# A change to a kernel

A Trainium2 kernel in raw Bass. Each change is traced through the code before it is run; then its result is given, and at the end why.

## The inputs

From the reference program:

~~~python
D_MODEL = 1024
BATCH = 1
SEQ = 256
DEPTH = 2
GRID_W = 64
CTX_LEN = 256
HEAD_DIM = 64
A_HEADS = 8
A_KV_HEADS = 2
B_HEADS = 8
NB_KH_MAX = 8
NB_KW = 16
C_HEADS = 16
C_KV_HEADS = 2
C_WINDOW = 128
Q_BLOCK = 128
D_FF = 2816
CONV_W = 3
ROPE_THETA = 10000.0
LN_EPS = 1e-5
RMS_EPS = 1e-6
NEG = -1e30
DN_ALPHA = (2 * DEPTH) ** 0.25
DN_BETA = (8 * DEPTH) ** -0.25
N_EVEN = (DEPTH + 1) // 2
N_ODD = DEPTH // 2
A_Q = A_HEADS * HEAD_DIM
A_KV = A_KV_HEADS * HEAD_DIM
B_W = B_HEADS * HEAD_DIM
EVEN_IN = A_Q + 2 * A_KV + 3 * B_W
EVEN_MIX = A_Q + B_W
C_Q = C_HEADS * HEAD_DIM
C_KV = C_KV_HEADS * HEAD_DIM
ODD_IN = C_Q + 2 * C_KV
ODD_MIX = C_Q
EPS = 1e-6
CONV_CH = 512
CONV_WIDTH = 31
N_HEADS = 8
V_DIM = 2 * HEAD_DIM
QK_W = N_HEADS * 2 * HEAD_DIM
ATTN_W = N_HEADS * V_DIM
ROPE_BASE = 10000.0
POOL_CH = 512
POOL_WINDOWS = (2, 4, 8, 16)
POOL_GROUP = POOL_CH // len(POOL_WINDOWS)
N_BRANCH = 3
D_FF_2 = -(-(8 * D_MODEL) // (3 * 256)) * 256
N_MOD = 6
COL_A = 0
def setup_inputs(seed=0):
    out = dict(first_inputs(seed))
    for name, value in second_inputs(seed + 1).items():
        if name != "x":
            out[name + "_2"] = value
    return out
def setup_inputs(seed=0):
    import zlib
    import numpy as np
    out = dict(_drawn_inputs(seed))
    spreads = {}
    factors = {'ctx': 4.601,
     'ada_b': 5.574,
     'ev_q_gain': 8.0,
     'ev_k_gain': 8.0,
     'ev_rpb': 8.0,
     'od_sink': 8.0,
     'ffn_conv_b': 8.0,
     'g_pre_mix_2': 6.291,
     'g_post_mix_2': 6.661,
     'b_gate_2': 8.0,
     'conv_b_2': 8.0,
     'conv_ln_g_2': 8.0,
     'conv_ln_b_2': 8.0,
     'lam_q1_2': 8.0,
     'lam_k1_2': 8.0,
     'lam_q2_2': 3.695,
     'lam_k2_2': 4.314,
     'subln_g_2': 8.0,
     'g_pre_ffn_2': 5.025,
     'g_post_ffn_2': 7.005}
    for name, (base, spread) in spreads.items():
        noise = np.random.default_rng([zlib.crc32(name.encode()), seed]).standard_normal(out[name].shape)
        drawn = base * np.exp(spread * noise) if base else spread * noise
        out[name] = __import__('jax').numpy.asarray(drawn.astype(out[name].dtype))
    for name, factor in factors.items():
        out[name] = (out[name] * factor).astype(out[name].dtype)
    return out
~~~

## The kernel

This version passes the check below. Parts that the changes do not touch are left out, as marked.

~~~python
from contextlib import ExitStack
import math
import numpy as np
import concourse.bass as bass
from concourse import mybir
F32 = mybir.dt.float32
F32R = mybir.dt.float32r
ALU = mybir.AluOpType
ACT = mybir.ActivationFunctionType
AX_X = mybir.AxisListType.X
P = 128
D = 1024
KC = D // P
S = 256
TOK = 2 * S
TT = TOK // P
HD = 64
# ... lines 18 to 36 left out
    at, out = 0, {}
# ... lines 38 to 41 left out
V1, NV1 = columns([("mod_b", 48), ("ln_g", 16), ("ln_b", 16), ("conv_w", 3 * 2 * FC), ("conv_b", 2 * FC),
                   ("q_gain", 1), ("k_gain", 1), ("sink", 16)])
# ... lines 44 to 54 left out
    def __init__(self, name, groups, tiles, n, emptied, kind="features", halved=True, source=None, first=0, skip=0):
        self.name, self.groups, self.tiles, self.n, self.kind, self.halved = name, groups, tiles, n, kind, halved
        self.emptied = emptied if isinstance(emptied, tuple) else (emptied, emptied)
        self.per = len(tiles)
        self.source, self.first, self.skip = source or name, first, skip
        self.bank = 4 if name.startswith("merge") else 0
        self.packed = name in ("down1_1", "up2_1", "down2_1")
        self.step = 8 if name.startswith("branch") else RING if self.per == 1 else 2
# ... lines 63 to 68 left out
    def modulation(b, l, *parts):
        plan.extend(Linear(f"mod{b}_{l}_{i}", 4, [8] * 4, 2, "vector", "rows", False) for i in parts)
# ... lines 71 to 114 left out
    slab, emptied, last, half = 0, {"scalar": 0, "vector": 0}, {i: None for i in (0, 1, 4, 5)}, 0
    for i, L in enumerate(plan):
        L.next = plan[i + 1] if i + 1 < len(plan) else None
        L.slab0, L.half0 = slab, half
        L.empty0 = dict(emptied)
        L.before = [last[L.bank], last[L.bank + 1]]
# ... lines 121 to 131 left out
    uses, last = [0] * (SPARE + WIDE), [0] * (SPARE + WIDE)
    for first, slots, start, parts, places in ((0, SPARE, 8, ("1_1_0",), [("mix1_0", g, 3) for g in (4, 5, 6)] + [("mix1_0", 7, 2), ("up1_0", 3, 5)]),
                          (0, SPARE, 8, ("2_1_0", "2_1_1"), [("merge_0", g, 1) for g in (5, 6, 7)] +
                           [("out_0", g, 2) for g in (4, 5, 6, 7)] + [("up2_0", 3, 21)]),
                          (SPARE, WIDE, 0, ("2_1_2",), [("branch_1", 3, WIDE), ("up2_1", 3, 2)])):
        slabs = iter([(part, k) for part in parts for k in range(16)])
        slot = first + start
        for name, g, count in places:
# ... lines 140 to 147 left out
def build(nc, T):
# ... lines 149 to 151 left out
    with ctx:
        def sem(name):
            return ctx.enter_context(nc.semaphore(name))
        bank = [ctx.enter_context(nc.psum_tensor(f"bank{i}", [P, 512], F32)) for i in range(8)]
# ... lines 156 to 160 left out
        def view(name, at, words, dt=F32):
# ... lines 162 to 169 left out
        QK_ = view("qk", R_2, 16 * TOK)
        VT_ = view("v_tokens", R_2 + 4 * 16 * TOK, TT * D)
        HF = view("h_space", R_H, KC * TOK)
        LF = view("l_space", R_L, KC * TOK)
        SC_ = view("conv_space", R_C, 8 * TOK)
        TMP_ = sb("tmp", 2 * TOK)
        RS_ = sb("rstd", TOK)
# ... lines 177 to 185 left out
        nsink = sb("minus_sink", 16)
        NS = 32
        smax = sb("smax", NS)
        ssum = sb("ssum", NS)
        srec = sb("srec", NS)
        ssink = sb("ssink", NS)
# ... lines 192 to 195 left out
        CL_ = view("conv_low", R_C, 8 * TOK, F32R)
# ... lines 197 to 199 left out
        X, QK, G, SC = chunks(X_, KC), chunks(QK_, 16), chunks(BIG, 24), chunks(SC_, 8)
        HH, HL, FH, FL, OH = chunks(HH_, KC), chunks(HL_, KC), chunks(FH_, FC), chunks(FL_, FC), chunks(OHL, 16)
        HS, O, CL = chunks(HF, KC), chunks(LF, KC), chunks(CL_, 8)
        CV, PM = SC[:, 0:4, :], SC[:, 4:8, :]
        TMP = chunks(TMP_, 2)
# ... lines 205 to 210 left out
        VT = VT_[:, :].rearrange("p (t d) -> p t d", t=TT)
        MOD = mod[:, :].rearrange("p (k j s) -> p k j s", k=4, s=2)
        MDS = mods[:, :].rearrange("p (l k c s) -> p l k c s", l=2, k=4, s=2)
# ... lines 214 to 216 left out
        PW = S + 2 * POOL_PAD
        PADS = BIG[:, 0:12 * PW]
        PP = PADS[:, 0:8 * PW].rearrange("p (c s n) -> p c s n", c=4, s=2)
# ... lines 220 to 222 left out
        BIAS = BIG[:, 13 * TOK:13 * TOK + 8 * 2 * S].rearrange("p (h q t) -> p h q t", h=8, q=2)
        MASKB = BIG[:, 22 * TOK:22 * TOK + 2 * S].rearrange("p (q t) -> p q t", q=2)
        MASKC = BIG[:, 23 * TOK:23 * TOK + 2 * S].rearrange("p (q t) -> p q t", q=2)
        COS, SIN = con[:, C_COS:C_COS + S], con[:, C_SIN:C_SIN + S]
        ONES, IDENT = con[:, C_ONE:C_ONE + P], con[:, C_ID:C_ID + P]
        def SELECT(q):
# ... lines 229 to 236 stand in the diff
        def vcol(layer, at, n=1):
            return vec[:, bass.ds(at + NV * (layer % 2), n)]
# ... lines 239 to 270 left out
        sc_done, nm_ready, ex_ready, pr_ready = sem("scores_done"), sem("max_ready"), sem("exp_ready"), sem("probs_ready")
        tr_done, pt_ready, pv_done, o_ready = sem("probs_turned"), sem("turned_copied"), sem("pv_done"), sem("o_ready")
# ... lines 273 to 288 left out
            def __init__(self, eng, s):
                self.eng, self.s, self.n = eng, s, 0
            def inc(self, ins):
                ins.then_inc(self.s, 1)
                self.n += 1
                return self.n
            def wait(self, n):
                self.eng.wait_ge(self.s, n)
            def link(self, ins):
                self.wait(self.inc(ins))
# ... lines 299 to 302 left out
            def __init__(self, L, g, u, turn):
                self.L, self.g, self.u, self.turn = L, g, u, turn
# ... lines 305 to 358 left out
        def begin(L, ahead, slabs=range(AHEAD_SLABS)):
            for k in slabs:
# ... lines 361 to 427 stand in the diff
            assert 3 * share["glu"] + 4 * share["p"] + 8 * share["q"] + 16 * share["kv"] + (last + 1) * share["gate"] >= 4 * (CONV_TAPS - 1)
        block = ctx.enter_context(nc.Block())
        @block.sync
        def _(sp):
            sp.dma_start(cvec[:, :], T["cvecs"]).then_inc(cvec_in, 16)
            for k in range(16):
                sp.dma_start(FIRST[:, k * SLAB * P:(k + 1) * SLAB * P],
                             T["w_mod1_0_0"][k // 4, k % 4]).then_inc(first_landed[k], 16)
            sp.dma_start(X[:, 0:2, :], T["x"][:, 0:2, :]).then_inc(x_in[0], 16)
            for L in ORDER:
                w = T["w_" + L.source]
                def load(at):
                    for j in range(L.per):
# ... lines 441 to 453 left out
                        for one in SPARE_LOADS.get((L.name, at.g), ()) if isinstance(at.g, int) else ():
                            _, slot, _, freed = SPARE_ORDER[one]
# ... lines 456 to 468 left out
        def _(pe):
# ... lines 470 to 548 left out
            def mod_slab(name, k):
                L = LIN["mod" + name]
                g, j = divmod(k, L.per)
                at = At(L, g, g % L.step, None)
                pe.wait_ge(*at.landed(j))
                slab = raw[:, at.slot(j):at.slot(j) + SLAB * P].rearrange("p (q n) -> p q n", q=4)
                mod_products(name, k, slab).then_inc(slab_done, 1)
# ... lines 556 to 628 left out
            def values_by_token(name, spaces, beside=None):
                L = LIN[name]
                at, tiles = L.empty0["scalar"], L.n // P
                def extra(g):
                    if g:
                        value_turn(spaces[(g - 1) % 2], at + g, tiles)
                    if beside is not None:
                        beside(g)
# ... lines 637 to 693 stand in the diff
            def coming():
# ... lines 695 to 704 left out
            def stored():
# ... lines 706 to 817 left out
            for l in range(2):
# ... lines 819 to 826 left out
                for i in range(3):
                    linear(f"gate_{l}_{i}", of_h(w), extra=lambda g: conv_norm(8 * i + g, l, w))
                n["pool"] += 4
                linear(f"group_{l}", lambda kc, at: PM[:, at.g, 0:w], [(pool_ready, n["pool"])])
                g4 = LIN[f"group_{l}"]
# ... lines 832 to 838 stand in the diff
                    if g == 0:
                        pe.wait_ge(h_ready, halves)
                        pe.wait_ge(rows_copied, n["rows"] + len(beside))
# ... lines 842 to 845 left out
                    if h > 1:
                        pe.wait_ge(h_ready, halves + h - 1)
# ... lines 848 to 903 left out
        def _(act):
# ... lines 905 to 952 left out
            def mod_copy(name):
                b, space, _ = MODS[name]
                if name == "1_0_0":
                    act.wait_ge(first_rows, 1)
                elif (name, 15) in SPARE_ORDER:
                    act.wait_ge(spare_done, SPARE_ORDER[name, 15][0])
                else:
                    act.wait_ge(slab_done, At(LIN["mod" + name], 3, 1, None).full())
                nc.scalar.copy(space[:, 0:256], bank[b][:, 0:256]).then_inc(rows_copied, 1)
# ... lines 962 to 998 left out
            def high_out(c):
                w = TOK if n["layer"] == 0 else S
                nc.scalar.copy(OH[:, c, 0:w], O[:, c, 0:w]).then_inc(hh_ready, 1)
# ... lines 1002 to 1120 left out
            def first_norm():
# ... lines 1122 to 1127 left out
                def high_normed(c):
# ... lines 1129 to 1133 left out
                    nc.scalar.copy(HH[:, c, :], O[:, c, :]).then_inc(hh_ready, 1)
                for c in range(KC):
                    n["norm"] += 1
                    act.wait_ge(norm_ready, n["norm"])
                    for s in range(1 + c % 2):
                        cols = slice(s * S, s * S + S)
                        ins = nc.scalar.activation(O[:, c, cols], X[:, c, cols], ACT.Identity,
                                                   scale=MDS[:, 0, 2, c, s:s + 1], bias=MDS[:, 0, 3, c, s:s + 1])
                    ins.then_inc(half_ready, 1)
                    if c == 0:
                        high_normed(0)
# ... lines 1145 to 1201 stand in the diff
            nc.scalar.activation(pairs, cvec[:, :].rearrange("p (k s) -> p k s", k=16), ACT.Silu).then_inc(silu_c, 1)
            act.wait_ge(vec_in, 32)
            act.wait_ge(small_ready, 3)
            for l in range(2):
                act.wait_ge(lam_ready, l + 1)
                nc.scalar.activation(small[:, 6 + 2 * l:8 + 2 * l], small[:, 2 + 2 * l:4 + 2 * l], ACT.Exp).then_inc(lam_exp, 1)
            mod_copy("1_0_0")
            for l in range(2):
                w, ns = (TOK, 2) if l == 0 else (S, 1)
                n["layer"] = l
                if l == 0:
                    modulate(0, 0, 0, 0, 2, False, LIN["ev_qk"])
                    def head_norm(g):
# ... lines 1215 to 1219 left out
                        if 0 <= j < 5:
# ... lines 1221 to 1223 left out
                            nc.scalar.activation(RS_[:, :], bank[6 + j % 2][:, :], ACT.Sqrt, scale=1.0 / HD,
                                                 bias=small[:, 1:2]).then_inc(hroot_ready, 1)
# ... lines 1226 to 1228 left out
                else:
                    copies("od_q", lambda at: G[:, at.g + 1, 0:S], lambda g: True, after=seam_od_after, between=seam_od)
                    copies("od_k", lambda at: G[:, at.g, :])
# ... lines 1232 to 1248 stand in the diff
                def ctx_modulated(g):
                    if 1 <= g < 5:
# ... lines 1251 to 1346 left out
            for l in range(2):
# ... lines 1348 to 1361 left out
                def gate(first, i):
                    def one(at):
                        act.wait_ge(slab_done, at.full())
                        nc.scalar.activation(G[:, at.g + first, 0:w], bank[at.u % 2][:, 0:w], ACT.Sigmoid,
                                             bias=vcol(l, at.g + (V2["b_gate"] + first))).then_inc(emptied["scalar"], 1)
# ... lines 1367 to 1379 left out
                def square_out(h):
                    for t in range(w // P):
                        cols = slice(t * P, t * P + P)
                        nc.scalar.activation(QK[:, h, cols], O[:, h, cols], ACT.Square,
                                             accum_out=ssink[:, 4 * h + t:4 * h + t + 1]).then_inc(sub_sq, 1)
# ... lines 1385 to 1389 left out
                def high_branch(first):
                    for c in range(first, first + 4):
                        nc.scalar.copy(HH[:, c, 0:w], SC[:, c, 0:w]).then_inc(hh_ready, 1)
# ... lines 1393 to 1405 stand in the diff
                act.wait_ge(sub_inverse, l + 1)
# ... lines 1407 to 1473 left out
        def _(dve):
# ... lines 1475 to 1680 left out
            def rope(chunk):
# ... lines 1682 to 1685 left out
                own.link(v.tensor_tensor(chunk, chunk, COS, ALU.mult))
                v.tensor_tensor(chunk, chunk, t, ALU.add).then_inc(rope_done, 1)
            def low_out(c):
# ... lines 1689 to 1760 stand in the diff
            quarters = IDENT.rearrange("p (i h g s) -> p i g h s", i=2, h=2, s=2)
# ... lines 1762 to 1766 left out
            v.tensor_scalar(nsink[:, :], vcol(1, V1["sink"], 16), -1.0, None, ALU.mult).then_inc(small_ready, 1)
            v.tensor_scalar(small[:, 13:14], vcol(0, V1["q_gain"]), SCALE, None, ALU.mult).then_inc(small_ready, 1)
# ... lines 1769 to 1779 left out
            for l in range(2):
                w, ns = (TOK, 2) if l == 0 else (S, 1)
                n["layer"] = l
                if l == 0:
# ... lines 1784 to 1798 left out
                    def bias_masked(at):
                        for h in range(2 * at.g, min(2 * at.g + 2, 8)):
                            v.tensor_tensor(BIAS[:, h, :, :], BIAS[:, h, :, :], MASKB, ALU.add).then_inc(bias_ready, 1)
# ... lines 1802 to 1805 left out
                else:
# ... lines 1807 to 1809 left out
                    products("od_q", between=seam_od)
                    n["x"] += KC
                    products("od_k", lambda at: turn_chunks((1, 2)))
# ... lines 1813 to 1819 stand in the diff
                        n["root"] += 1
                        n["stat"] += 1
                        dve.wait_ge(root_ready, n["root"])
                        v.reciprocal(RS_[:, S:TOK], RS_[:, S:TOK]).then_inc(ctx_inverse, 1)
# ... lines 1824 to 2334 left out
        for i, first in enumerate(GATES):
# ... lines 2336 to 2365 left out
        count = np.clip(t + w // 2, 0, S) - np.clip(t - w // 2, 0, S)
# ... lines 2367 to 2371 left out
    first = np.clip(col - 8, 0, GRID_W - 16)
    near = (col[None, :] >= first[:, None]) & (col[None, :] < first[:, None] + 16)
    window = np.abs(t[None, :] - t[:, None]) <= 128
# ... lines 2375 to 2387 left out
~~~

## The check

Each version is built for the chip and then run in the instruction-level simulator with its race detector on. The run must end, and the outputs must be finite and agree with the reference within bounds. A version can fail by a data race, a semaphore race, a deadlock, NaN or inf, wrong values, a read of memory that it has not written, or a refusal by the build. The simulator fills memory that was never written with NaN and refuses most reads of bytes that still belong to an earlier tile.

## Change 1, to the kernel above

~~~diff
--- before.py
+++ after.py
@@ -229,8 +229,9 @@
             return IDENT[:, 32 * q:32 * q + 1].to_broadcast([P, P])
         ROT, HEADS = con[:, C_ROT:C_ROT + P], con[:, C_HEAD:C_HEAD + P]
         PROB = [HS[:, i, :] for i in range(6)]
-        PROBT = [HS[:, 6 + i, :] for i in range(2)]
-        PAIR_PROBT = PROBT + [SC[:, 2 + i, :] for i in range(2)]
+        DIFF_PROBT = [HS[:, 6 + i, :] for i in range(2)] + [RS_[:, :], TMP[:, 1, :]]
+        HEAD_PROB = PROB + [SC[:, i, :] for i in range(2)]
+        HEAD_PROBT = [HS[:, 6 + i, :] for i in range(2)] + [SC[:, 2 + i, :] for i in range(4)] + [TMP[:, i, :] for i in range(2)]
         PAIR_SCORES = [bank[i] for i in (2, 3, 4, 1)]
         DIFF_SCORES = [bank[i] for i in (2, 3, 4, 0)]
         OUTB = bank[7]
@@ -361,67 +362,93 @@
                 ahead((At(L, k // L.per, k // L.per, None), k % L.per))
         def streams(ap, ns):
             return ap.rearrange("p (s n) -> p s n", s=ns)
-        def units_pair(qchunk, kchunk, chunk0, vcols, tiles, mask, sink, shared):
+        def pairs_of_heads(qchunk, kchunk, chunk0, vcols, tiles, mask, sink, shared):
             out = []
             for c in range(8 if sink else 4):
                 for qt in tiles:
                     keys = slice(0, TOK) if qt < 2 else slice(S, TOK)
-                    k0 = keys.start // P
+                    count, k0 = (keys.stop - keys.start) // P, keys.start // P
                     v0 = vcols + (0 if shared else c * P)
                     halves = [slice(HD * i, HD * i + HD) for i in range(2)]
                     out.append(dict(
-                        subs=[(G[rows, qchunk + c, qt * P:(qt + 1) * P], G[rows, kchunk + (0 if shared else c), keys])
-                              for rows in halves],
-                        T=keys.stop - keys.start, diff=False, sink=c if sink else None,
-                        masks=None if qt >= 2 or mask is None else [mask(2 * c + i, qt) for i in range(2)],
-                        v=[[VT[:, k0 + t, v0 + HD * i:v0 + HD * i + HD] for t in range((keys.stop - keys.start) // P)]
-                           for i in range(2)],
-                        rows=halves, out=O[:, chunk0 + c, qt * P:(qt + 1) * P]))
+                        subs=[[(G[rows, qchunk + c, t * P:(t + 1) * P], G[rows, kchunk + (0 if shared else c), keys])
+                               for rows in halves] for t in (qt, qt + 1)],
+                        T=count * P, sink=c if sink else None,
+                        masks=None if qt >= 2 or mask is None else [[mask(2 * c + i, t) for i in range(2)] for t in (qt, qt + 1)],
+                        v=[[VT[:, k0 + t, v0 + HD * i:v0 + HD * i + HD] for t in range(count)] for i in range(2)],
+                        rows=halves, out=O[:, chunk0 + c, qt * P:(qt + 2) * P]))
             return out
-        def units_diff(tiles):
+        def pairs_of_maps(tiles):
             out = []
             for h in range(8):
                 for qt in tiles:
                     keys = slice(0, TOK) if qt < 2 else slice(S, TOK)
-                    k0 = keys.start // P
-                    subs = [(QK[HD * i:HD * i + HD, h, qt * P:(qt + 1) * P], QK[HD * i:HD * i + HD, 8 + h, keys])
-                            for i in range(2)]
-                    out.append(dict(subs=subs, T=keys.stop - keys.start, masks=None, diff=True, sink=None,
-                                    v=[[VT[:, k0 + t, h * P:(h + 1) * P] for t in range((keys.stop - keys.start) // P)]],
-                                    rows=[slice(0, P)], out=O[:, h, qt * P:(qt + 1) * P]))
+                    count, k0 = (keys.stop - keys.start) // P, keys.start // P
+                    out.append(dict(
+                        subs=[[(QK[HD * i:HD * i + HD, h, t * P:(t + 1) * P], QK[HD * i:HD * i + HD, 8 + h, keys])
+                               for i in range(2)] for t in (qt, qt + 1)],
+                        T=count * P, masks=None, sink=None, v=[[VT[:, k0 + t, h * P:(h + 1) * P] for t in range(count)]],
+                        rows=[slice(0, P)], out=O[:, h, qt * P:(qt + 2) * P]))
             return out
+        class Attention:
+            def __init__(self, pairs, diff, beside, ends):
+                self.pairs, self.diff, self.beside, self.ends = pairs, diff, beside, ends
+                self.sets, self.stores = (1, 2) if diff else (2, 1)
+                self.scores = DIFF_SCORES if diff else PAIR_SCORES
+                self.probt = DIFF_PROBT if diff else HEAD_PROBT
+                self.tiles, self.first, self.owner = [], [], []
+                for j, pair in enumerate(pairs):
+                    uses = [(0,), (1,)] if pair["T"] == TOK else [(0, 1)]
+                    self.tiles.append(uses)
+                    self.first.append(len(self.owner))
+                    self.owner += [j] * len(uses)
+                self.count, self.uses = len(pairs), len(self.owner)
+            def prob(self, s, i):
+                if self.diff:
+                    return PROB[s % 2] if i == 0 else PROB[2 + s % 4]
+                return HEAD_PROB[(2 * s + i) % 8]
+            def of(self, j):
+                return [(self.first[j] + k, xs) for k, xs in enumerate(self.tiles[j])]
+            def slabs(self, j):
+                done, start = 0, 0
+                for end in self.ends:
+                    if j < end:
+                        return done + 16 * (j - start) // (end - start)
+                    done, start = done + 16, end
+                return done
+            def copied(self, j):
+                return self.beside[self.ends.index(j)] if j in self.ends else None
+        BESIDE = {"block1": ("1_0_1", "1_0_2", "1_1_1"), "window": ("2_0_0", "1_1_2"),
+                  "diff_0": ("2_0_1", "2_0_2"), "diff_1": ()}
         ATT = {
-            "block1": units_pair(0, 4, 0, 0, range(4), None, False, True) +
-                      units_pair(5, 9, 4, P, range(4), lambda h, qt: BIAS[:, h, qt, :], False, False),
-            "window": units_pair(1, 0, 0, 0, range(2), lambda h, qt: MASKC[:, qt, :], True, True),
-            "diff_0": units_diff(range(4)),
-            "diff_1": units_diff(range(2)),
+            "block1": Attention(pairs_of_heads(0, 4, 0, 0, (0, 2), None, False, True) +
+                                pairs_of_heads(5, 9, 4, P, (0, 2), lambda h, qt: BIAS[:, h, qt, :], False, False),
+                                False, BESIDE["block1"], (5, 10, 15)),
+            "window": Attention(pairs_of_heads(1, 0, 0, 0, (0,), lambda h, qt: MASKC[:, qt, :], True, True),
+                                False, BESIDE["window"], (4, 7)),
+            "diff_0": Attention(pairs_of_maps((0, 2)), True, BESIDE["diff_0"], (7, 14)),
+            "diff_1": Attention(pairs_of_maps((0,)), True, BESIDE["diff_1"], ()),
         }
-        AHEAD = 2
         SUMS = {"down1_1": 0, "up2_1": KC - 2, "down2_1": KC + 2 * FC - 4}
         def side_by_side(at):
             return at.L.packed and not (isinstance(at.g, int) and at.g < 2)
         BY_POOL = (1, 3, 5, 7)
         SEAM_NORMS = {"od": 2 * KC, "up": 3 * KC}
-        MODS = {"2_0_1": (1, TMP[:, 0, :], 7), "2_0_2": (1, TMP[:, 1, :], 6),
+        MODS = {"2_0_1": (1, TMP[:, 0, 0:S], 7), "2_0_2": (1, TMP[:, 0, S:TOK], 6),
                 "1_1_0": (5, SC[:, 7, :], 5), "2_1_1": (5, SC[:, 6, :], 5),
-                "1_0_1": (0, SC[:, 6, :], 5), "1_0_2": (0, SC[:, 7, :], 6), "1_1_1": (0, SC[:, 4, :], 4),
+                "1_0_1": (0, SC[:, 6, 0:S], 5), "1_0_2": (0, SC[:, 7, :], 6), "1_1_1": (0, SC[:, 6, S:TOK], 4),
                 "1_1_2": (0, SC[:, 7, :], 4), "2_0_0": (0, SC[:, 6, :], 6)}
         for name in ("1_0_0", "2_1_0", "2_1_2"):
             MODS[name] = (6, SC[:, 7, :], 6)
-        BESIDE = {"block1": ("1_0_1", "1_0_2", "1_1_1"), "window": ("2_0_0", "1_1_2"),
-                  "diff_0": ("2_0_1", "2_0_2"), "diff_1": ()}
         def columns_of(name):
             return bank[MODS[name][2]][:, 0:32]
-        def mods_until(units, slabs, u):
-            if slabs == 48:
-                return min(2 * u, 16 + u)
-            return min(slabs, u * slabs // (len(units) - (2 if units[0]["diff"] else 0)))
-        BRANCH_FROM = {"diff_0": 30, "diff_1": 2}
-        CHUNKS = {"block1": (4, 0), "window": (2, 0), "diff_0": (4, 0), "diff_1": (2, 0)}
-        def chunk_over(name, u):
-            per, first = CHUNKS[name]
-            return first + u // per - 1 if u >= 0 and u % per == 0 and first + u // per else None
+        BRANCH_FROM = {"diff_0": 15, "diff_1": 1}
+        CHUNKS = {"block1": (2, 6), "window": (1, 4), "diff_0": (2, 6), "diff_1": (1, 5)}
+        def chunks_left(name):
+            return range(CHUNKS[name][1], KC)
+        def chunk_over(name, j):
+            per, last = CHUNKS[name]
+            return j // per if j >= 0 and j % per == per - 1 and j // per < last else None
         TAP_SHARE = [{"glu": 6, "p": 2, "q": 2, "kv": 0, "gate": 5}, {"glu": 4, "p": 2, "q": 3, "kv": 1, "gate": 4}]
         CONV_DONE = [15, 15]
         for share, last in zip(TAP_SHARE, CONV_DONE):
@@ -637,57 +664,71 @@
                 linear(name, of_h(L.n, L.first), extra=extra)
                 value_turn(spaces[(L.groups - 1) % 2], at + L.groups, tiles)
             def attend(name):
-                units, beside = ATT[name], BESIDE[name]
-                diff = units[0]["diff"]
-                sets = 1 if diff else 2
-                banks, probt = (DIFF_SCORES, PROBT) if diff else (PAIR_SCORES, PAIR_PROBT)
-                slabs = 16 * len(beside)
-                j0, u0, t0 = n["sub"], n["unit"], n["turned"]
-                def scores(u):
-                    if u >= 2:
-                        pe.wait_ge(ex_ready, j0 + 2 * u - 2)
-                    for i, (q, k) in enumerate(units[u]["subs"]):
-                        pe.matmul(banks[(2 * u + i) % 4][:, 0:units[u]["T"]], q, k, start=True, stop=True).then_inc(sc_done, 1)
-                def turn(u):
-                    for i in range(sets):
-                        k = sets * u + i
-                        pe.wait_ge(pr_ready, t0 + k + 1)
-                        if k >= 2:
-                            pe.wait_ge(pt_ready, t0 + k - 1)
-                        src = PROB[(2 * u + 2 - sets + i) % 6]
-                        for t in range(units[u]["T"] // P):
-                            ins = pe.transpose(bank[5 + k % 2][:, t * P:(t + 1) * P], src[:, t * P:(t + 1) * P], IDENT)
-                        ins.then_inc(tr_done, 1)
-                def values(u):
-                    pe.wait_ge(pt_ready, t0 + sets * (u + 1))
-                    if u0 + u:
-                        pe.wait_ge(o_ready, u0 + u)
-                    unit = units[u]
-                    last = unit["T"] // P - 1
-                    for t in range(last + 1):
-                        for i, rows in enumerate(unit["rows"]):
-                            p = probt[(sets * u + i) % len(probt)][:, t * P:(t + 1) * P]
-                            if diff:
-                                ins = pe.matmul(OUTB[:, 0:P], p, unit["v"][i][t], start=(t == 0), stop=(t == last))
-                            else:
-                                ins = pe.matmul(OUTB[rows, 0:P], unit["v"][i][t], p, start=(t == 0), stop=(t == last))
+                A = ATT[name]
+                e0, t0, p0, o0 = n["exps"], n["turned"], n["pair"], n["stored"]
+                def scores(j):
+                    pair = A.pairs[j]
+                    w = pair["T"]
+                    for s, tiles in A.of(j):
+                        if s >= 2:
+                            pe.wait_ge(ex_ready, e0 + 2 * s - 2)
+                        for x in tiles:
+                            first = tiles.index(x) * w
+                            for i, (q, k) in enumerate(pair["subs"][x]):
+                                ins = pe.matmul(A.scores[(2 * s + i) % 4][:, first:first + w], q, k, start=True, stop=True)
+                                if x == tiles[-1]:
+                                    ins.then_inc(sc_done, 1)
+                def turn(j):
+                    for s, _ in A.of(j):
+                        for i in range(2 - A.sets, 2):
+                            k = A.sets * s + i - (2 - A.sets)
+                            pe.wait_ge(pr_ready, t0 + k + 1)
+                            if k >= 2:
+                                pe.wait_ge(pt_ready, t0 + k - 1)
+                            src = A.prob(s, i)
+                            for t in range(TT):
+                                ins = pe.transpose(bank[5 + k % 2][:, t * P:(t + 1) * P], src[:, t * P:(t + 1) * P], IDENT)
+                            ins.then_inc(tr_done, 1)
+                def values(j):
+                    pair, uses = A.pairs[j], A.of(j)
+                    pe.wait_ge(pt_ready, t0 + A.sets * (uses[-1][0] + 1))
+                    if o0 + j:
+                        pe.wait_ge(o_ready, o0 + A.stores * j)
+                    last = pair["T"] // P - 1
+                    for s, tiles in uses:
+                        for x in tiles:
+                            cols = slice(x * P, x * P + P)
+                            for t in range(last + 1):
+                                for i, rows in enumerate(pair["rows"]):
+                                    b = tiles.index(x) * (last + 1) + t
+                                    p = A.probt[(A.sets * s + i) % len(A.probt)][:, b * P:(b + 1) * P]
+                                    if A.diff:
+                                        ins = pe.matmul(OUTB[:, cols], p, pair["v"][i][t], start=(t == 0), stop=(t == last))
+                                    else:
+                                        ins = pe.matmul(OUTB[rows, cols], pair["v"][i][t], p, start=(t == 0), stop=(t == last))
                     ins.then_inc(pv_done, 1)
-                for u in range(AHEAD):
-                    scores(u)
-                for u in range(len(units)):
-                    if u + AHEAD < len(units):
-                        scores(u + AHEAD)
-                    for k in range(mods_until(units, slabs, u), mods_until(units, slabs, u + 1)):
+                def modulation(j):
+                    for k in range(A.slabs(j), A.slabs(j + 1)):
                         if k and k % 16 == 0:
                             pe.wait_ge(rows_copied, n["rows"] + k // 16)
-                        mod_slab(beside[k // 16], k % 16)
-                    turn(u)
-                    if u:
-                        values(u - 1)
-                values(len(units) - 1)
-                n["sub"] += len(units) * 2
-                n["unit"] += len(units)
-                n["turned"] += len(units) * sets
+                        mod_slab(A.beside[k // 16], k % 16)
+                scores(0)
+                for j in range(A.count):
+                    if j + 1 < A.count:
+                        scores(j + 1)
+                    if A.diff:
+                        modulation(j)
+                        turn(j)
+                    else:
+                        turn(j)
+                        modulation(j)
+                    if j:
+                        values(j - 1)
+                values(A.count - 1)
+                n["exps"] += 2 * A.uses
+                n["turned"] += A.sets * A.uses
+                n["pair"] += A.count
+                n["stored"] += A.stores * A.count
             def chunk_ready(count=KC):
                 n["h"] += count
                 return [(h_ready, n["h"])]
@@ -832,7 +873,7 @@
                 pe.wait_ge(root_ready, ROOTS + 7 * l + 2)
                 pe.wait_ge(emptied["scalar"], g4.empty0["scalar"] + 4)
                 attend(f"diff_{l}")
-                pe.wait_ge(o_ready, n["unit"])
+                pe.wait_ge(o_ready, n["stored"])
                 beside = BESIDE[f"diff_{l}"]
                 halves = chunk_ready()[0][1]
                 def head(g):
@@ -1145,57 +1186,62 @@
                     elif c > 1:
                         high_normed(c - 1)
                 high_normed(KC - 1)
-            def attend(name, finish, vl=0):
-                units, beside = ATT[name], BESIDE[name]
-                diff = units[0]["diff"]
-                sets = 1 if diff else 2
-                banks, probt = (DIFF_SCORES, PROBT) if diff else (PAIR_SCORES, PAIR_PROBT)
-                copied = {next(u for u in range(len(units)) if mods_until(units, 16 * len(beside), u) >= 16 * (i + 1)): part
-                          for i, part in enumerate(beside[:-1])}
-                j0, u0, t0 = n["sub"], n["unit"], n["turned"]
-                def exps(u):
-                    unit = units[u]
-                    for i in range(2):
-                        j = 2 * u + i
-                        act.wait_ge(nm_ready, j0 + j + 1)
-                        if u >= 3:
-                            act.wait_ge(tr_done, t0 + sets * (u - 3) + (1 if diff else i + 1))
-                        m = smax[:, j % NS:j % NS + 1]
-                        if unit["sink"] is not None:
-                            nc.scalar.activation(ssink[:, j % NS:j % NS + 1], vcol(vl, V1["sink"] + unit["sink"] + 8 * i),
-                                                 ACT.Exp, bias=m)
-                        nc.scalar.activation(PROB[j % 6][:, 0:unit["T"]], banks[j % 4][:, 0:unit["T"]], ACT.Exp,
-                                             bias=m,
-                                             accum_out=ssum[:, j % NS:j % NS + 1]).then_inc(ex_ready, 1)
-                def copy(u):
-                    w = units[u]["T"]
-                    for i in range(sets):
-                        k = sets * u + i
-                        act.wait_ge(tr_done, t0 + k + 1)
-                        if u >= 2:
-                            act.wait_ge(pv_done, u0 + u - 1)
-                        nc.scalar.copy(probt[k % len(probt)][:, 0:w], bank[5 + k % 2][:, 0:w]).then_inc(pt_ready, 1)
-                for u in range(AHEAD):
-                    exps(u)
-                for u in range(len(units)):
-                    if u in copied:
-                        mod_copy(copied[u])
-                    if u + AHEAD < len(units):
-                        exps(u + AHEAD)
-                    if u == BRANCH_FROM.get(name):
+            def attend(name, finish, vl=0, between=None):
+                A = ATT[name]
+                m0, t0, p0, o0 = n["exps"], n["turned"], n["pair"], n["stored"]
+                def exps(j):
+                    pair = A.pairs[j]
+                    w = pair["T"]
+                    for s, tiles in A.of(j):
+                        for i in range(2):
+                            act.wait_ge(nm_ready, m0 + 2 * s + i + 1)
+                            if A.diff and i == 0:
+                                if s >= 2:
+                                    act.wait_ge(pr_ready, t0 + s - 1)
+                            elif s >= 4:
+                                act.wait_ge(tr_done, t0 + A.sets * (s - 4) + (1 if A.diff else i + 1))
+                            for x in tiles:
+                                at = (4 * j + 2 * i + x) % NS
+                                m, first = smax[:, at:at + 1], tiles.index(x) * w
+                                if pair["sink"] is not None:
+                                    nc.scalar.activation(ssink[:, at:at + 1], vcol(vl, V1["sink"] + pair["sink"] + 8 * i),
+                                                         ACT.Exp, bias=m)
+                                ins = nc.scalar.activation(A.prob(s, i)[:, first:first + w],
+                                                           A.scores[(2 * s + i) % 4][:, first:first + w], ACT.Exp,
+                                                           bias=m, accum_out=ssum[:, at:at + 1])
+                            ins.then_inc(ex_ready, 1)
+                def copy(j):
+                    for s, _ in A.of(j):
+                        for i in range(A.sets):
+                            k = A.sets * s + i
+                            act.wait_ge(tr_done, t0 + k + 1)
+                            if k >= len(A.probt):
+                                act.wait_ge(pv_done, p0 + A.owner[(k - len(A.probt)) // A.sets] + 1)
+                            nc.scalar.copy(A.probt[k % len(A.probt)], bank[5 + k % 2][:, :]).then_inc(pt_ready, 1)
+                exps(0)
+                for j in range(A.count):
+                    part = A.copied(j)
+                    if part is not None:
+                        mod_copy(part)
+                    if A.diff and j + 1 < A.count:
+                        exps(j + 1)
+                    if j == BRANCH_FROM.get(name):
                         begin(LIN["branch" + name[4:]], ahead)
-                    if not diff and u == len(units) - 1:
+                    if not A.diff and j == A.count - 1:
                         begin(LIN[f"mix1_{vl}"], ahead, (0,))
-                    copy(u)
-                    c = chunk_over(name, u - 2)
+                    copy(j)
+                    if not A.diff and j + 1 < A.count:
+                        exps(j + 1)
+                    if between is not None:
+                        between(j)
+                    c = chunk_over(name, j - 3)
                     if c is not None:
-                        act.wait_ge(o_ready, u0 + u - 2)
+                        act.wait_ge(o_ready, o0 + A.stores * (j - 2))
                         finish(c)
-                if beside and not diff:
-                    mod_copy(beside[-1])
-                n["sub"] += len(units) * 2
-                n["unit"] += len(units)
-                n["turned"] += len(units) * sets
+                n["exps"] += 2 * A.uses
+                n["turned"] += A.sets * A.uses
+                n["pair"] += A.count
+                n["stored"] += A.stores * A.count
             act.wait_ge(cvec_in, 16)
             act.wait_ge(padded_clear, 1)
             pairs = padded[:, MOD_AT:NPADDED].rearrange("p (k r) -> p k r", k=16)[:, :, 0:2]
@@ -1232,17 +1278,16 @@
                     values_by_token("od_v", VALUES1)
                     for c in range(KC):
                         gain_after(1, 0, c)
-                    def high_and_ctx(c):
-                        high_out(c)
-                        if c == 2:
+                    def ctx_squares(j):
+                        if j == 2:
                             act.wait_ge(ctx_in, 16)
-                        if 2 <= c < 6:
-                            for k in range(2 * c - 4, 2 * c - 2):
+                        if 2 <= j < 6:
+                            for k in range(2 * j - 4, 2 * j - 2):
                                 nc.scalar.activation(O[:, k, S:TOK], X[:, k, S:TOK], ACT.Square).then_inc(pool_sq, 1)
-                    attend("window", high_and_ctx, l)
+                    attend("window", high_out, l, ctx_squares)
                 begin(LIN[f"mix1_{l}"], ahead, (1,))
-                act.wait_ge(o_ready, n["unit"])
-                for c in range(7 - l, KC):
+                act.wait_ge(o_ready, n["stored"])
+                for c in chunks_left(("block1", "window")[l]):
                     high_out(c)
                 if l == 1:
                     root(5, S, 1.0 / D, 1, first=S)
@@ -1393,13 +1438,11 @@
                 attend(f"diff_{l}", square_out)
                 act.wait_ge(silu_c, 1 + 4 * (l + 1))
                 high_branch(0)
-                if l == 0:
-                    mod_copy("2_0_2")
                 act.wait_ge(emptied["scalar"], LIN[f"group_{l}"].empty0["scalar"] + 4)
-                act.wait_ge(pv_done, n["unit"])
+                act.wait_ge(pv_done, n["pair"])
                 high_branch(4)
-                act.wait_ge(o_ready, n["unit"])
-                for h in range(7 - l, 8):
+                act.wait_ge(o_ready, n["stored"])
+                for h in chunks_left(f"diff_{l}"):
                     square_out(h)
                 act.wait_ge(sub_sq, (32, 48)[l])
                 nc.scalar.activation(smax[:, :], ssink[:, :], ACT.Sqrt, scale=1.0 / P, bias=small[:, 1:2]).then_inc(sub_root, 1)
@@ -1689,72 +1732,84 @@
                 w = TOK if n["layer"] == 0 else S
                 low(lambda _: OH[:, 8 + c, :], lambda _: O[:, c, :], lambda _: OH[:, c, :], 1, w)
             def attend(name, lam=None, finish=None, opens=None):
-                units = ATT[name]
-                banks = DIFF_SCORES if units[0]["diff"] else PAIR_SCORES
-                j0, u0 = n["sub"], n["unit"]
-                def maxima(u):
-                    unit = units[u]
-                    w = unit["T"]
-                    for i in range(2):
-                        j = 2 * u + i
-                        dve.wait_ge(sc_done, j0 + j + 1)
-                        sc = banks[j % 4]
-                        if unit["masks"] is not None:
-                            own.link(v.tensor_tensor(sc[:, 0:S], sc[:, 0:S], unit["masks"][i], ALU.add))
-                        m = smax[:, j % NS:j % NS + 1]
-                        ins = v.reduce_max(m, sc[:, 0:w], AX_X, negate=True)
-                        if unit["sink"] is not None:
-                            own.link(ins)
-                            k = unit["sink"] + 8 * i
-                            ins = v.tensor_scalar(m, m, nsink[:, k:k + 1], None, ALU.min)
-                        ins.then_inc(nm_ready, 1)
-                def normalise(u):
-                    unit = units[u]
-                    w, j = unit["T"], 2 * u
-                    dve.wait_ge(ex_ready, j0 + j + 2)
-                    cols = slice(j % NS, j % NS + 2)
-                    if unit["sink"] is not None:
-                        own.link(v.tensor_tensor(ssum[:, cols], ssum[:, cols], ssink[:, cols], ALU.add))
-                    own.link(v.reciprocal(srec[:, cols], ssum[:, cols]))
-                    p0, r0 = PROB[j % 6][:, 0:w], srec[:, j % NS:j % NS + 1]
-                    p1, r1 = PROB[(j + 1) % 6][:, 0:w], srec[:, j % NS + 1:j % NS + 2]
-                    if not unit["diff"]:
-                        v.tensor_scalar(p0, p0, r0, None, ALU.mult).then_inc(pr_ready, 1)
-                        v.tensor_scalar(p1, p1, r1, None, ALU.mult).then_inc(pr_ready, 1)
+                A = ATT[name]
+                e0, p0 = n["exps"], n["pair"]
+                def maxima(j, uses=slice(None)):
+                    pair = A.pairs[j]
+                    for s, tiles in A.of(j)[uses]:
+                        for i in range(2):
+                            dve.wait_ge(sc_done, e0 + 2 * s + i + 1)
+                            sc, at = A.scores[(2 * s + i) % 4], (4 * j + 2 * i + tiles[0]) % NS
+                            if pair["masks"] is not None:
+                                own.link(v.tensor_tensor(sc[:, 0:S], sc[:, 0:S], pair["masks"][tiles[0]][i], ALU.add))
+                            m = smax[:, at:at + len(tiles)]
+                            ins = v.reduce_max(m, sc[:, :] if len(tiles) == 1 else streams(sc[:, :], 2), AX_X, negate=True)
+                            if pair["sink"] is not None:
+                                own.link(ins)
+                                k = pair["sink"] + 8 * i
+                                ins = v.tensor_scalar(m, m, nsink[:, k:k + 1], None, ALU.min)
+                            ins.then_inc(nm_ready, 1)
+                def normalise(j):
+                    pair = A.pairs[j]
+                    w = pair["T"]
+                    at = 4 * j % NS
+                    for s, tiles in A.of(j):
+                        dve.wait_ge(ex_ready, e0 + 2 * s + 2)
+                        cols = slice(at + tiles[0], at + 4, 2) if len(tiles) == 1 else slice(at, at + 4)
+                        if pair["sink"] is not None:
+                            own.link(v.tensor_tensor(ssum[:, cols], ssum[:, cols], ssink[:, cols], ALU.add))
+                        own.link(v.reciprocal(srec[:, cols], ssum[:, cols]))
+                        if A.diff:
+                            for x in tiles:
+                                s0, r1 = ssum[:, at + x:at + x + 1], srec[:, at + 2 + x:at + 3 + x]
+                                ins = v.scalar_tensor_tensor(r1, s0, lam, r1, ALU.mult, ALU.mult)
+                                own.inc(ins)
+                            own.wait(own.n)
+                            for x in tiles:
+                                first = tiles.index(x) * w
+                                p0, p1 = A.prob(s, 0)[:, first:first + w], A.prob(s, 1)[:, first:first + w]
+                                ins = v.scalar_tensor_tensor(p1, p1, srec[:, at + 2 + x:at + 3 + x], p0, ALU.mult, ALU.add)
+                            ins.then_inc(pr_ready, 1)
+                            continue
+                        for i in range(2):
+                            for x in tiles:
+                                p = A.prob(s, i)[:, tiles.index(x) * w:tiles.index(x) * w + w]
+                                ins = v.tensor_scalar(p, p, srec[:, at + 2 * i + x:at + 2 * i + x + 1], None, ALU.mult)
+                            ins.then_inc(pr_ready, 1)
+                def store(j):
+                    dve.wait_ge(pv_done, p0 + j + 1)
+                    out = A.pairs[j]["out"]
+                    if not A.diff:
+                        v.tensor_copy(out, OUTB[:, 0:S]).then_inc(o_ready, 1)
                         return
-                    s0 = ssum[:, j % NS:j % NS + 1]
-                    own.link(v.scalar_tensor_tensor(r1, s0, lam, r1, ALU.mult, ALU.mult))
-                    v.scalar_tensor_tensor(p1, p1, r1, p0, ALU.mult, ALU.add).then_inc(pr_ready, 1)
-                def store(u):
-                    dve.wait_ge(pv_done, u0 + u + 1)
-                    if units[u]["diff"]:
-                        r0 = srec[:, 2 * u % NS:2 * u % NS + 1]
-                        v.tensor_scalar(units[u]["out"], OUTB[:, 0:P], r0, None, ALU.mult).then_inc(o_ready, 1)
-                    else:
-                        v.tensor_copy(units[u]["out"], OUTB[:, 0:P]).then_inc(o_ready, 1)
-                for u in range(AHEAD):
-                    maxima(u)
-                normalise(0)
-                for u in range(len(units)):
-                    if u + AHEAD < len(units):
-                        maxima(u + AHEAD)
-                    if u + 1 < len(units):
-                        normalise(u + 1)
-                    if u:
-                        store(u - 1)
-                    c = chunk_over(name, u - 3)
+                    for x in range(2):
+                        r0 = srec[:, (4 * j + x) % NS:(4 * j + x) % NS + 1]
+                        v.tensor_scalar(out[:, x * P:x * P + P], OUTB[:, x * P:x * P + P], r0, None,
+                                        ALU.mult).then_inc(o_ready, 1)
+                maxima(0)
+                for j in range(A.count):
+                    normalise(j)
+                    if A.diff and j + 1 < A.count:
+                        maxima(j + 1, slice(0, 1))
+                    if j >= 2:
+                        store(j - 2)
+                    if j + 1 < A.count:
+                        maxima(j + 1, slice(1, 2) if A.diff else slice(0, 2))
+                    c = chunk_over(name, j - 4)
                     if finish is not None and c is not None:
                         finish(c)
-                    if u == BRANCH_FROM.get(name):
+                    if j == BRANCH_FROM.get(name):
                         begin(LIN["branch" + name[4:]], ahead)
-                    if opens is not None and u == len(units) - 1:
+                    if opens is not None and j == A.count - 1:
                         begin(LIN[opens], ahead, (0,))
-                store(len(units) - 1)
-                n["sub"] += len(units) * 2
-                n["unit"] += len(units)
+                store(A.count - 2)
+                store(A.count - 1)
+                n["exps"] += 2 * A.uses
+                n["pair"] += A.count
+                n["stored"] += A.stores * A.count
                 if opens is not None:
                     begin(LIN[opens], ahead, (1,))
-                dve.wait_ge(o_ready, n["unit"])
+                dve.wait_ge(o_ready, n["stored"])
             v.memset(padded[:, :], 0.0).then_inc(padded_clear, 1)
             v.memset(bank[6][:, 0:256], 0.0).then_inc(rows_clear, 1)
             dve.wait_ge(const_in, 16)
@@ -1813,7 +1868,7 @@
                     products("od_v", lambda at: turn_chunks((0, 3)))
                     turn_chunks(range(4, 9))
                     attend("window", finish=low_out, opens="mix1_1")
-                for c in range(7 - l, KC):
+                for c in chunks_left(("block1", "window")[l]):
                     low_out(c)
                 def ctx_normed(g):
                     if g == 0:
~~~

### Trace

1. Hunks in order.
 - Names: DIFF_PROBT (HS 6, 7, RS_, TMP 1); HEAD_PROB (HS 0 to 5, SC 0, 1); HEAD_PROBT (HS 6, 7, SC 2 to 5, TMP 0, 1).
 - Work unit: one 128-row tile becomes a pair of tiles. `Attention` numbers "uses" s: two per pair if T=512, else one holding both tiles. MODS spaces and CHUNKS change.
 - PE `attend`: scores, turn, values, modulation; banks 2, 3, 4, 1 or 0, transposes in 5/6, output in 7 columns 0:256; counters exps, pair, stored.
 - PE waits `o_ready` at n["stored"].
 - ACT `attend`: exps, copies, mod copies, `between`. The window's ctx squares move to j=2..5; the late copy of 2_0_2 goes; tails use chunks_left.
 - DVE `attend`: maxima, normalise, store. Tail likewise.

2. Counts. block1 has 16 pairs alternating 2 uses, 1 use: 24 uses. window: 8 pairs, 16 uses. diff_0: 16 pairs, 24 uses. diff_1: 8 pairs, 16 uses. Per use, sc_done, nm_ready and ex_ready each rise by 2; pr_ready, tr_done and pt_ready rise by `sets` (2 heads, 1 diff). pv_done rises 1 per pair, because `ins.then_inc(pv_done, 1)` follows all the loops. o_ready rises 1 or 2 per pair, as `stores` says. The three engines' end-of-attend additions agree.

3. Score banks. Use s writes `A.scores[(2 * s + i) % 4]` after `ex_ready >= e0+2s-2`, which is both exps of use s-2. For s=2 that is e0+2. In a two-tile use, x=0 fills 0:256 and x=1 fills 256:512, both start=True. The second start clears bits, not data, as the Trainium skill's PSUM page says, and neither product accumulates afterwards. The increment sits on x=tiles[-1] for each i, and matmuls complete in program order. Each bank takes one row half, so row tiles do not share a bank.

4. Statistics. Slot is (4j+2i+x)%32. Single use x=1 of j=0: maxima writes column 1 and 3; normalise uses slice(1,4,2), again 1 and 3. Two-tile j=1: reduce of [P,2,256] gives columns 4:6 and 6:8; normalise takes 4:8. At j=7 the slice ends at 32, inside NS. Slots recur after eight pairs, long after the exp and store that read them. The stride-2 views are legal SBUF operands. Mask and sink arise only with T=512 (single-tile uses), so `masks[tiles[0]]` and the [P,1] min fit. Dependent DVE operations go through `own.link`, or own.inc followed by `own.wait(own.n)`.

5. Can exp overwrite a probability in use? Heads: index (2s+i)%8 recurs at s-4; the wait is tr_done t0+2(s-4)+i+1, exactly that transpose. Diff i=1: PROB[2+s%4], wait t0+s-3, transpose s-4. Diff i=0: PROB[s%2] is read only by normalise of s-2; `pr_ready, t0 + s - 1` is that one. Each closes on its number.

6. Transposed buffers. turn k waits pt_ready t0+k-1, copy k-2, the last reader of bank 5+k%2. copy k >= len(probt) waits pv_done for the owner of k-4 (diff) or of use s-4 (heads). Example: diff_0 k=6 (pair 4, uses 6, 7): owner[2]=1, wait p0+2. values reads block b = index(x)*(last+1)+t; for T=256, x=1 these are blocks 2 and 3, matching exp's offset 256. All four blocks are written by exp before transposing, so no NaN enters.

7. Output bank. x=0's whole t loop finishes before x=1's start, so clearing bits costs no partial sum; the two heads' groups lie in different quadrants. values(j) waits o_ready o0+stores*j, all earlier stores. Diff store reads srec 4j+x, the untouched reciprocal of map 0, while map 1's was scaled by s0*lam; the algebra r0*(p0+lam*s0*r1*p1) is as before.

8. Could the new order lock? Diff: ACT exps(j+1) needs normalise(j), on DVE before maxima(j+1), and a transpose of pair j-1 or earlier. With all-two-use pairs, s+1-4 is in j-1, and turn(j-1) waits for copies of at most pair j-2 before its own first k. DVE maxima of the second use needs PE scores that need exps of pair j only. store(j-2) needs values(j-2), PE trip j-1, which needs store(j-3). Heads: exps(j+1) follows copy(j); turn(j) needs normalise(j), whose exps ran in trip j-1; k=2s+2 waits for copy 2s, which ACT issues in that same copy(j). No cycle appears. On the last trip the loop stores count-3, and the tail stores count-2 and count-1.

9. Modulation. block1 slabs(5)=16, slabs(10)=32, slabs(15)=48: copies at j=5, 10, 15 all follow PE trips 4, 9, 14. modulation(5) starts at k=16 and waits for rows+1, copied at the head of ACT trip 5. window: 4, 7, with 8 trips. diff_0: 7, 14, so the removed `mod_copy("2_0_2")` now runs at j=14 and the row count is unchanged. Mod banks 0 and 1 are outside the respective score lists.

10. Do spaces collide? mod_copy writes 256 words; SC 6 halves hold 1_0_1 and 1_1_1, SC 7 holds 1_0_2, and HEAD buffers stop at SC 5. In diff, TMP 0 holds both mod rows while TMP 1 and RS_ are transposed probabilities. The old 1_1_1 row in SC 4, which would collide, has moved.

11. Who else uses RS_, TMP and SC 0 to 5 during attention? ACT's first write follows a DVE pr_ready and PE's tr_done, so DVE's and ACT's own earlier uses precede it. Later DVE uses follow `dve.wait_ge(o_ready, n["stored"])`. Bodies of `low`, conv_norm and other engines are left out; nothing printed shows a conflicting access.

12. Chunks. block1: ACT finishes c=0..5 at j=4,6,..14, DVE at 5,7,..15; left 6, 7. window: ACT j=3..6, DVE 4..7, c=0..3; left 4..7. diff_1: ACT j=3..7, c=0..4; left 5..7, so sub_sq totals 32 then 48. ACT's wait o0+stores*(j-2) covers pairs through j-3. DVE's low of trip J+1 needs ACT trip J, which needs no DVE work past trip J.

13. Context squares: 8 in all at j=2..5, k=0..7, writing O columns 256:512, which the window outputs (0:256) never touch. The `ctx_in` wait comes earlier than before; what gates that DMA is left out, and no printed line ties it to a later window event. The initial values of the new n keys are also left out.

14. Forecast: no fault follows from the printed lines. The riskiest access is ACT's write of RS_ and TMP 1 as transposed storage, closed by the pv_done owner wait inside and by the pr_ready/tr_done chain and the final o_ready wait at the edges. Remaining risk lies in unseen users of those buffers and in the ctx load. A pass is expected.

Verdict before the run: it passes the check (chance of passing: 77 in 100).

### Result

The version passed the check. It also gave the right result on a Trainium2 chip.

## Why change 1 passed

A near version failed with a data race:

~~~text
PsumBankConflict: PSUM bank conflict (core 0): PE WRITE(bank7) and the earlier DVE READ(bank7) both use PSUM bank 7, partitions 0-31, and nothing orders them: the earlier instruction is DVE instruction #116 and engine PE is only synchronized with DVE instructions through #113.
Prior Instruction I-19584 : DVE TensorCopy wait:S[pv_done]>=1 out=[dt.float32@l_space_54_set:[[4096, 128], [1, 256]]] in=[dt.float32@bank7_set:[[512, 128], [1, 256]]]  update:S[o_ready]++1
[cut]
~~~

From that version to this one (the hunks that bear on the fault; 6 others are left out):

~~~diff
--- before.py
+++ after.py
@@ -690,10 +693,10 @@
                     pair, uses = A.pairs[j], A.of(j)
                     pe.wait_ge(pt_ready, t0 + A.sets * (uses[-1][0] + 1))
-                    if o0 or j >= 2:
-                        pe.wait_ge(o_ready, o0 + A.stores * max(j - 1, 0))
+                    if o0 + j:
+                        pe.wait_ge(o_ready, o0 + A.stores * j)
                     last = pair["T"] // P - 1
                     for s, tiles in uses:
                         for x in tiles:
-                            cols = slice((j % 2) * S + x * P, (j % 2) * S + x * P + P)
+                            cols = slice(x * P, x * P + P)
                             for t in range(last + 1):
                                 for i, rows in enumerate(pair["rows"]):
@@ -1781,19 +1779,21 @@
                 def store(j):
                     dve.wait_ge(pv_done, p0 + j + 1)
-                    first, out = (j % 2) * S, A.pairs[j]["out"]
+                    out = A.pairs[j]["out"]
                     if not A.diff:
-                        v.tensor_copy(out, OUTB[:, first:first + S]).then_inc(o_ready, 1)
+                        v.tensor_copy(out, OUTB[:, 0:S]).then_inc(o_ready, 1)
                         return
                     for x in range(2):
                         r0 = srec[:, (4 * j + x) % NS:(4 * j + x) % NS + 1]
-                        v.tensor_scalar(out[:, x * P:x * P + P], OUTB[:, first + x * P:first + x * P + P], r0, None,
+                        v.tensor_scalar(out[:, x * P:x * P + P], OUTB[:, x * P:x * P + P], r0, None,
                                         ALU.mult).then_inc(o_ready, 1)
                 maxima(0)
                 for j in range(A.count):
                     normalise(j)
-                    if j + 1 < A.count:
-                        maxima(j + 1)
+                    if A.diff and j + 1 < A.count:
+                        maxima(j + 1, slice(0, 1))
                     if j >= 2:
                         store(j - 2)
+                    if j + 1 < A.count:
+                        maxima(j + 1, slice(1, 2) if A.diff else slice(0, 2))
                     c = chunk_over(name, j - 4)
                     if finish is not None and c is not None:
~~~

The easiest place to break is bank 7, which receives every pair's output. PE writes it in `values(j)` and DVE reads it in `store(j)`.

The passing version always uses columns 0:256 and waits `if o0 + j: pe.wait_ge(o_ready, o0 + A.stores * j)`. Every earlier store has therefore read the bank before PE writes again.

The near version alternated column halves with `(j % 2) * S` and waited only `if o0 or j >= 2`, for `max(j - 1, 0)` pairs. In block1 o0 is 0, so `values(1)` had no o_ready wait. It could write columns 256:512 while `store(0)` read 0:256. The message's reader is a TensorCopy waiting `pv_done>=1`, which is `store(0)`. The writer is likely `values(1)`, since `values(2)` would already wait for o_ready 1.

The rule comes from the message and from the Trainium skill's PSUM page: two engines conflict per bank and 32-partition quadrant, and disjoint columns do not help.

The stricter wait still completes. `values(j-2)`, in PE trip j-1, needs stores only through j-3, and `store(j-2)` comes in DVE trip j. The chip run was right as well.

The trace in hindsight. Step 7 decided it: "values(j) waits o_ready o0+stores*j, all earlier stores". That closes bank 7, although the step argued from has_written bits and did not name the bank conflict that the near run showed. Step 8 recounts: the wait forms no cycle, with `store(j-2)` needing only PE trip j-1. Step 14 ranked RS_ and TMP 1 as riskiest, whereas the near run points to bank 7.

Steps 11 and 13 rested on left-out lines: unseen users of RS_ and TMP, the gate of the ctx load and the initial counters. The pass shows no fault there in the simulated run, and the chip run was right too.

To carry over. When a change lets PE write one part of a PSUM bank while another engine empties a different part, check that the write waits for every earlier read of that bank and quadrant; disjoint columns are not enough.
